# A change to a kernel

A Trainium2 kernel in raw Bass. Each change is traced through the code before it is run; then its result is given, and at the end why.

## The inputs

From the reference program:

~~~python
D_MODEL = 1024
BATCH = 1
SEQ = 256
DEPTH = 2
DEC_BATCH = 8
DEC_SEQ = 8
PAST_LEN = 1024
PAGE_SIZE = 128
F32 = jnp.float32
RMS_EPS = 1e-6
CONV_WIDTH = 4
SSD_HEADS = 8
SSD_HEAD_DIM = 64
SSD_INNER = SSD_HEADS * SSD_HEAD_DIM
SSD_GROUPS = 2
SSD_STATE = 64
SSD_CONV_DIM = SSD_INNER + 2 * SSD_GROUPS * SSD_STATE
SSD_CHUNK = 64
HG_HEADS = 4
HG_KEY = 128
HG_VAL = 128
HG_INNER = HG_HEADS * HG_VAL
HG_CHUNK = 16
MLA_HEADS = 8
MLA_Q_LORA = 256
MLA_KV_LORA = 256
MLA_NOPE = 64
MLA_ROPE = 32
MLA_V = 64
MLA_INNER = MLA_HEADS * MLA_V
ROPE_THETA = 10000.0
Q_BLOCK = 128
LRU_WIDTH = 512
LRU_BLOCKS = 8
LRU_BLOCK_DIM = LRU_WIDTH // LRU_BLOCKS
LRU_C = 8.0
N_BRANCH = 4
BRANCH_WIDTH = 512
IN_SIZES = (SSD_INNER, SSD_CONV_DIM, SSD_HEADS,
            HG_HEADS * HG_KEY, HG_HEADS * HG_KEY, HG_INNER, HG_INNER,
            MLA_Q_LORA, MLA_KV_LORA, MLA_ROPE,
            LRU_WIDTH, LRU_WIDTH,
            N_BRANCH * D_MODEL)
D_IN = sum(IN_SIZES)
MOE_GROUPS = 4
~~~

## The kernel

This version passes the check below. Parts that the changes do not touch are left out, as marked.

~~~python
from contextlib import ExitStack
import concourse.bass as bass
import numpy as np
from concourse import mybir
ALU = mybir.AluOpType
ACT = mybir.ActivationFunctionType
AX = mybir.AxisListType
F32 = mybir.dt.float32
I32 = mybir.dt.int32
U32 = mybir.dt.uint32
P = 128
DEPTH, D, SEQ, NB, TS = 2, 1024, 256, 8, 8
NSAMP = NB * TS
T = SEQ + NSAMP
KD = D // P
NREQ = 1 + NB
# ... lines 17 to 20 left out
NH, HD, NST = 8, 64, 64
# ... lines 22 to 24 left out
NEXP, HID = 32, 256
# ... lines 26 to 28 left out
BIG = 1e30
# ... lines 30 to 32 left out
NDENSE = 40
# ... lines 34 to 39 left out
        self.sem, self.n = sem, 0
    def link(self, eng, ins):
        self.n += 1
        ins.then_inc(self.sem, 1)
        eng.wait_ge(self.sem, self.n)
# ... lines 45 to 55 left out
    return K.nc.scalar.activation(out, total, ACT.Sqrt, bias=K.eps[:, 0:1], scale=1.0 / n)
# ... lines 57 to 62 left out
        mm = pe.matmul(K.ps[32 * q:32 * q + NREQ, bank, :], silu_c, panel[:, q * 512:(q + 1) * 512], start=first, stop=last)
# ... lines 64 to 68 left out
        ins = K.nc.vector.tensor_copy(dst[32 * q:32 * q + NREQ, part, :], K.ps[32 * q:32 * q + NREQ, bank, :])
# ... lines 70 to 72 left out
        ins = K.nc.scalar.copy(dst[32 * q:32 * q + NREQ, 0, :], K.ps[32 * q:32 * q + NREQ, bank, :])
# ... lines 74 to 76 left out
        mm = pe.transpose(K.ps[:, bank, m * P:(m + 1) * P], rows[:, part, m * P:(m + 1) * P], K.ident[:, :])
# ... lines 78 to 85 left out
    return K.nc.vector.scalar_tensor_tensor(out=K.gain[:, n], in0=K.mod[:, 24 * n + 8:24 * n + 16, :], scalar=1.0,
                                            in1=K.cols[:, c:c + 8].unsqueeze(2).to_broadcast([P, 8, NREQ]),
                                            op0=ALU.add, op1=ALU.mult)
def load_in_panel(K, sp, l, n, j, win):
    sp.dma_start(win[:, j], K.d["w_in"][l, n].rearrange("o p k n -> p (o k) n")).then_inc(K.sem(f"in_loaded{j}"), 16)
class Filler:
# ... lines 92 to 94 left out
        self.K, self.l, self.win, self.done, self.copied, self.loaded = K, l, win, 0, 0, IN_SLOTS
# ... lines 96 to 108 left out
    def products(self, pe, count):
        K = self.K
        for _ in range(min(count, self.TILES * KD - self.done)):
            i, k = self.done // KD, self.done % KD
            j = (self.FIRST + i) % IN_SLOTS
            if k == 0:
                pe.wait_ge(K.lsem(f"fl_loaded{j}"), 16 * (i // IN_SLOTS + 1))
                if i >= 2:
                    pe.wait_ge(K.lsem(f"fl_copied{i % 2}"), i // 2)
            mm = pe.matmul(K.ps[:, self.BANKS[i % 2], 0:T], self.win[:, j, k, :], K.h[:, k, :], start=(k == 0), stop=(k == KD - 1))
            if k == KD - 1:
                mm.then_inc(K.lsem("fl_done"), 1)
            self.done += 1
    def copy(self, act, count=1):
        K = self.K
        for _ in range(count):
            i = self.copied
            act.wait_ge(K.lsem("fl_done"), i + 1)
            K.nc.scalar.copy(K.proj[:, self.FIRST + i, :], K.ps[:, self.BANKS[i % 2], 0:T]).then_inc(K.lsem(f"fl_copied{i % 2}"), 1)
            self.copied += 1
# ... lines 129 to 134 left out
def sum_over_partitions(K, pe, out, tiles, start=True):
    for n, tile in enumerate(tiles):
        mm = pe.matmul(out, K.ones[:, :], tile, start=(n == 0), stop=(n == len(tiles) - 1))
# ... lines 138 to 144 left out
def normalise_on_vector(K, dve, link, n, tag, rstd):
    v, s = K.nc.vector, K.sem
    def scale(i):
        v.tensor_tensor(K.h[:, 2 * i:2 * i + 2, :], K.x[:, 2 * i:2 * i + 2, :],
                        rstd.unsqueeze(1).to_broadcast([P, 2, T]), ALU.mult).then_inc(s(tag + "_scaled"), 1)
# ... lines 150 to 211 left out
def projection_stage(K, l, G, win, wmod, F):
# ... lines 213 to 215 left out
    rows, wsm = spare_panel(wmod), wmod[:, 2, 0:KD * (ROPE + NH)].rearrange("p (k c) -> p k c", k=KD)
    dtt = wmod[0:NH, 2, 1024:1024 + 3 * T].rearrange("p (q t) -> p q t", q=3)
    with (K.tile("conv_in", [P, 10, NB, 3], F32) as cin, K.tile("conv_out", [P, 10, NREQ, 3], F32) as cout,
# ... lines 219 to 221 left out
        t = work[:, :].rearrange("p (n h t) -> p n h t", n=3, h=4)
        rstd = work[:, 0:T]
        @block.sync
        def _(sp):
# ... lines 226 to 232 stand in the diff
                load_in_panel(K, sp, l, slice(n, n + 1), n % IN_SLOTS, win)
                k = (n - 3) // IN_SLOTS
                if n == IN_SLOTS * k + 3 and 1 <= k < KD:
                    sp.wait_ge(s("late_used"), k)
                    load_late_mod(K, sp, l, slice(k, k + 1), wmod)
            h0T, h0 = ssd_states(K)
            sp.dma_start(h0T, K.d["ssm_T"][l]).then_inc(s("h0T_loaded"), 16)
            sp.dma_start(h0, K.d["ssm_P"][l]).then_inc(s("h0_loaded"), 16)
            F.load_first(sp)
        @block.tensor
        def _(pe):
# ... lines 244 to 251 left out
            for n in range(NDENSE):
# ... lines 253 to 277 left out
        def _(dve):
# ... lines 279 to 288 left out
            v.tensor_copy(K.dt[:, :], K.ps[ROPE:ROPE + NH, SMALL, 0:T]).then_inc(s("dt_copied"), 1)
# ... lines 290 to 303 left out
        def _(act):
# ... lines 305 to 310 left out
            def evacuate(n0, n1):
                for n in range(n0, n1):
                    act.wait_ge(s("in_tile_done"), n + 1)
                    a.copy(K.proj[:, n, :], K.ps[:, n % BANKS, 0:T]).then_inc(s("in_evacuated"), 1)
# ... lines 315 to 326 left out
            a.activation(dtt[:, 1, :], dtt[:, 0, :], ACT.Exp).then_inc(s("wend_exp"), 1)
# ... lines 328 to 335 left out
def conv_on_vector(K, dve, link, xx, cin, cout):
# ... lines 337 to 346 left out
    v.tensor_copy(cout[:, :, 1:NREQ, :], seg[:, :, :, TS:SEG])
# ... lines 348 to 359 left out
def dt_on_scalar(K, act, link, dtt):
    a, s = K.nc.scalar, K.sem
    act.wait_ge(s("dt_copied"), 1)
    link(a.activation(dtt[:, 0, :], K.dt[:, :], ACT.Identity, bias=K.cols[0:NH, C_DTB:C_DTB + 1]))
    link(a.activation(dtt[:, 1, :], dtt[:, 0, :], ACT.Abs))
    link(a.activation(K.acol[:, :], K.cols[0:NH, C_ALOG:C_ALOG + 1], ACT.Exp))
    link(a.activation(dtt[:, 1, :], dtt[:, 1, :], ACT.Exp, scale=-1.0))
    a.activation(dtt[:, 2, :], dtt[:, 1, :], ACT.Ln, bias=1.0).then_inc(s("dt_ready"), 1)
def dt_on_vector(K, dve, link, dtt):
    v, s = K.nc.vector, K.sem
# ... lines 370 to 378 stand in the diff
    v.tensor_tensor(K.wend[:, :], dtt[:, 1, :], K.dt[:, :], ALU.mult)
def hgrn_gates_on_scalar(K, act, link, G, t, lb):
    a, s, x = K.nc.scalar, K.sem, K.proj[:, HF0:HF0 + 4, :]
    act.wait_ge(s("lb_diff"), 1)
# ... lines 383 to 393 left out
def hgrn_gates_on_vector(K, dve, link, G, t, lb):
    v, s, x = K.nc.vector, K.sem, K.proj[:, HF0:HF0 + 4, :]
    bc = lambda c: c.unsqueeze(2).to_broadcast([P, 4, T])
    v.tensor_tensor(lb[:, 3, :], K.cols[:, C_HG1:C_HG1 + 4], K.cols[:, C_HG0:C_HG0 + 4], ALU.subtract
# ... lines 398 to 414 left out
    link(v.tensor_tensor(t[:, 1], t[:, 1], t[:, 0], ALU.subtract))
    link(v.tensor_tensor(t[:, 1], t[:, 1], t[:, 2], ALU.add))
    for h in range(4):
        v.tensor_tensor_scan(G.b[:, h, :], K.keep[:, :], t[:, 1, h, :], 0.0, ALU.mult, ALU.add)
# ... lines 419 to 422 left out
def ssd_stage(K, l, F):
    nc, s = K.nc, K.sem
    REG = ((0, P, 0, SEQ, 0), (P, P, P, P, SEQ), (SEQ, NSAMP, SEQ, NSAMP, SEQ + P))
    SC = SEQ + P + NSAMP
    ACS_BANKS = (4, 5, 0)
    with ExitStack() as e:
# ... lines 429 to 441 stand in the diff
        block = e.enter_context(nc.Block(no_gpsimd_drain=True))
        XB, BB, CB = K.proj[:, XBC0:XBC0 + 4], K.proj[:, XBC0 + 4], K.proj[:, XBC0 + 5]
        @block.sync
        def _(sp):
            F.load(sp, 7)
            sp.wait_ge(s("ssm_out_ready"), 1)
            sp.dma_start(K.d["o_ssm"][l], hout[:, :, :, :]).then_inc(s("ssm_stored"), 16)
            F.load(sp, 2)
            sp.wait_ge(s("ssm_stored"), 16)
        @block.tensor
        def _(pe):
            for r, (s0, n, _, _, _) in enumerate(REG):
# ... lines 454 to 460 stand in the diff
            for g in range(2):
                for s0, n, t0, m, c0 in REG:
                    mm = pe.matmul(K.ps[0:n, 4 + g, c0:c0 + m], BB[64 * g:64 * g + 64, s0:s0 + n],
# ... lines 464 to 473 stand in the diff
            pe.wait_ge(s("ssd_c_pad"), 1)
            for n in range(2):
                for j in range(4):
                    for g in range(2):
                        half = slice(64 * g, 64 * g + 64)
                        mm = pe.matmul(K.ps[32 * j:32 * j + 32, g, n * 256:(n + 1) * 256], c_pad[half, 4 * n + j, :],
# ... lines 480 to 506 stand in the diff
                for r in range(2):
# ... lines 508 to 520 stand in the diff
        @block.vector
        def _(dve):
            v, link = nc.vector, lambda ins: K.vc.link(dve, ins)
            link(v.memset(c_pad, 0.0))
            v.tensor_copy(c_pad[:, :, 0:TS], CB[:, SEQ:T].rearrange("p (b t) -> p b t", t=TS)).then_inc(s("ssd_c_pad"), 1)
            v.memset(cbm[:, :, :], 0.0)
            v.memset(E[:, :, :], 0.0)
# ... lines 528 to 532 left out
            v.tensor_copy(bT[:, 0:2, :].rearrange("p r n -> p (r n)"), K.ps[:, 3, 0:2 * P])
            v.tensor_copy(bT[0:NSAMP, 2, :], K.ps[0:NSAMP, 3, 2 * P:3 * P])
            v.tensor_copy(rT[:, 0:2].rearrange("p r q h -> p (r q h)"), K.ps[:, 3, 3 * P:3 * P + 6 * NH])
            link(v.tensor_copy(rT[0:NSAMP, 2].rearrange("p q h -> p (q h)"), K.ps[0:NSAMP, 3, 3 * P + 6 * NH:3 * P + 9 * NH]))
            dve.sem_inc(s("ssd_tm_read"), 1)
            for out, q in ((xdt, 1), (xw, 2)):
                for r in range(3):
                    ins = v.tensor_tensor(out[:, r].rearrange("p (h d) -> p h d", h=NH),
                                          xT[:, r].rearrange("p (h d) -> p h d", h=NH),
                                          rT[:, r, q, :].unsqueeze(2).to_broadcast([P, NH, HD]), ALU.mult)
# ... lines 543 to 550 stand in the diff
                v.tensor_tensor(cbm[:, g, 0:SEQ + P], K.ps[:, 4 + g, 0:SEQ + P], K.causal[:, 0:SEQ + P], ALU.mult)
                link(v.tensor_tensor(cbm[0:NSAMP, g, SEQ + P:SC], K.ps[0:NSAMP, 4 + g, SEQ + P:SC],
                                     K.causal[0:NSAMP, SEQ + P:SC], ALU.mult))
# ... lines 554 to 567 stand in the diff
                link(v.tensor_tensor(K.proj[:, Z0 + q, SEQ:T], K.proj[:, Z0 + q, SEQ:T], yi[:, q, :], ALU.add))
# ... lines 569 to 575 stand in the diff
                    ins = v.tensor_scalar(E[0:n, h % 2, c0:c0 + m], K.ps[0:n, ACS_BANKS[h % 3], t0:t0 + m], rT[0:n, r, 0, h:h + 1],
                                          0.0, ALU.subtract, ALU.min)
                ins.then_inc(s("ssd_seg"), 1)
                if h >= 1:
# ... lines 580 to 600 stand in the diff
            for q in range(4):
# ... lines 602 to 612 stand in the diff
            act.wait_ge(s("ssd_carried"), 1)
            for g in range(2):
                a.copy(carried[:, g].rearrange("p n c -> p (n c)"), K.ps[:, g, :]).then_inc(s("ssd_carried_copied"), 1)
            F.copy(act, 3)
            for h in range(NH):
                act.wait_ge(s("ssd_seg"), h + 1)
                a.activation(E[:, h % 2, :], E[:, h % 2, :], ACT.Exp).then_inc(s("ssd_E"), 1)
                if h in (3, 5, 7):
                    F.copy(act)
# ... lines 622 to 635 stand in the diff
    TILES = ((0, P), (P, P), (SEQ, NSAMP))
    with (K.tile("u_hg_D", [P, 3, 4, T], F32) as Dk, K.tile("hg_mask", [P, len(HG_LEVELS) - 1, T], I32) as mask,
          nc.Block(no_gpsimd_drain=True) as block):
        q = K.proj[:, HQ0:HQ0 + 4, :]
# ... lines 640 to 644 left out
        def halves(ap, L):
# ... lines 646 to 649 left out
            if L <= TS:
                return w[:, :, 0:L // 2], w[:, :, L // 2:L], w[:, :, L // 2 - 1:L // 2].to_broadcast([P, 4 * T // L, L // 2])
            return (w[:, :, :, 0:L // 2], w[:, :, :, L // 2:L],
                    w[:, :, :, L // 2 - 1:L // 2].to_broadcast([P, 4, SEQ // L, L // 2]))
# ... lines 654 to 664 left out
        def _(dve):
            v, link = nc.vector, lambda ins: K.vc.link(dve, ins)
            link(v.memset(G.A[:, :, SEQ:T], 0.0))
            def decays(n):
                L = HG_LEVELS[n]
# ... lines 670 to 672 left out
                v.tensor_tensor(d2, b2, ref, ALU.subtract).then_inc(s("hg_seg"), 1)
            def weights(n):
                L = HG_LEVELS[n]
# ... lines 676 to 711 left out
        def _(act):
            for n, L in enumerate(HG_LEVELS):
# ... lines 714 to 716 left out
                if n >= 1:
                    F.copy(act, 2 if n == 1 else n % 2)
        @block.tensor
        def _(pe):
            for h in range(4):
                for r, (t0, n) in enumerate(TILES):
                    mm = pe.matmul(gram(3, h, r), G.k[:, h, t0:t0 + n], q[:, h, t0:t0 + n], start=True, stop=True)
            mm.then_inc(s("hg_gram"), 1)
            F.products(pe, 16)
            for n, L in enumerate(HG_LEVELS):
                F.products(pe, 3)
# ... lines 728 to 731 left out
                for h in range(4):
# ... lines 733 to 735 left out
                    for r, (t0, w) in enumerate(TILES[:3 if L <= TS else 2]):
                        mm = pe.matmul(gram(3 * (n % 2), h, r), W[:, h, t0:t0 + w], W[:, h, t0:t0 + w],
                                       start=True, stop=True)
                mm.then_inc(s("hg_gram"), 1)
def hgrn_output_stage(K, l, G, F):
    nc, s = K.nc, K.sem
    REG = ((0, P), (P, P), (SEQ, NSAMP))
    with ExitStack() as e:
        sb = lambda n, sh: e.enter_context(K.tile("t_" + n, sh, F32))
# ... lines 745 to 751 stand in the diff
        O = K.proj[:, HQ0:HQ0 + 4, :]
        @block.sync
        def _(sp):
            for h in range(4):
                if h >= 2:
                    sp.wait_ge(s("hg_state_ready"), h - 1)
                sp.dma_start(s0[:, h % 2], K.d["hgrn"][l, h]).then_inc(s(f"hg_s0_loaded{h % 2}"), 16)
# ... lines 759 to 768 left out
        def _(dve):
# ... lines 770 to 780 left out
            v.tensor_tensor(prompt(kw), G.b[:, :, SEQ - 1:SEQ].to_broadcast([P, 4, SEQ]), prompt(G.b), ALU.subtract)
            v.tensor_tensor(sample(kw), bS[:, :, :, TS - 1:TS].to_broadcast([P, 4, NB, TS]), bS, ALU.subtract
# ... lines 783 to 786 left out
            for n, (dst, sig) in enumerate(((vT, "hg_vT"), (kwT, "hg_kwT"))):
                dve.wait_ge(s("hg_tm"), n + 1)
                v.tensor_copy(dst[:, 0:2].rearrange("p r h c -> p r (h c)"), K.ps[:, 0 + 3 * n:2 + 3 * n, :])
                v.tensor_copy(dst[0:NSAMP, 2].rearrange("p h c -> p (h c)"), K.ps[0:NSAMP, 2 + 3 * n, :]).then_inc(s(sig), 1)
            dve.wait_ge(s("hg_vT"), 1)
# ... lines 792 to 799 stand in the diff
                link(v.tensor_tensor(sout[:, h % 2, 1:NREQ], s0[:, h % 2], be[:, h].unsqueeze(2).to_broadcast([P, NB, P]), ALU.mult))
                dve.wait_ge(s("hg_o"), h + 1)
                B = 2 * (h % 2)
                v.tensor_copy(O[:, h, :], K.ps[:, B, 0:T]).then_inc(s("hg_o_copied"), 1)
                dve.wait_ge(s("hg_state"), h + 1)
                v.tensor_copy(sout[:, h % 2, 0], K.ps[:, B + 1, 2 * P:3 * P])
                so = sout[:, h % 2, 1:NREQ].rearrange("p (a b) n -> p a (b n)", a=2)
                v.tensor_tensor(so, so, K.ps[:, 4:6, :], ALU.add).then_inc(s("hg_state_ready"), 1)
# ... lines 808 to 811 left out
        def _(act):
# ... lines 813 to 821 left out
            F.copy(act, 2)
            for h in range(4):
                act.wait_ge(s("hg_carried"), h + 1)
                a.copy(carried[:, h % 2].rearrange("p n c -> p (n c)"), K.ps[:, 2 * (h % 2) + 1, 0:2 * P]
                       ).then_inc(s("hg_carried_copied"), 1)
                if h >= 2:
                    F.copy(act)
# ... lines 829 to 835 left out
        def _(pe):
# ... lines 837 to 846 left out
            F.products(pe, 8)
# ... lines 848 to 853 left out
            for h in range(4):
                B = 2 * (h % 2)
                F.products(pe, 4)
# ... lines 857 to 860 left out
                for b in range(NB):
                    r0, c0 = 32 * (b % 4), P * (b // 4)
                    mm = pe.matmul(K.ps[r0:r0 + 32, B + 1, c0:c0 + P], q_pad[:, h, b, :], s0[:, h % 2, b], start=True, stop=True)
                mm.then_inc(s("hg_carried"), 1)
                o = K.ps[:, B, :]
                pe.matmul(o[:, 0:P], vT[:, 0, h], G.A[:, h, 0:P], start=True, stop=True)
                pe.matmul(o[:, P:SEQ], vT[:, 0, h], G.A01[:, h], start=True, stop=False)
                pe.matmul(o[:, P:SEQ], vT[:, 1, h], G.A[:, h, P:SEQ], start=False, stop=True)
                pe.matmul(o[:, SEQ:T], vT[0:NSAMP, 2, h], G.A[0:NSAMP, h, SEQ:T], start=True, stop=False)
                pe.wait_ge(s("hg_carried_copied"), h + 1)
                for n in range(2):
                    mm = pe.matmul(o[:, SEQ + n * 32:SEQ + (n + 1) * 32], carried[:, h % 2, n], K.row_select[:, :],
                                   start=False, stop=(n == 1))
                mm.then_inc(s("hg_o"), 1)
                pe.matmul(K.ps[:, B + 1, 2 * P:3 * P], kwT[:, 0, h], vT[:, 0, h], start=True, stop=False)
                pe.matmul(K.ps[:, B + 1, 2 * P:3 * P], kwT[:, 1, h], vT[:, 1, h], start=False, stop=True)
                pe.wait_ge(s("hg_vm"), h + 1)
# ... lines 878 to 885 stand in the diff
            F.products(pe, 8)
            sum_of_squares(3)
            F.products(pe, 8)
LN_FLOOR = 1e-18
LOG_LN_FLOOR = -41.44653167389282
def lru_gates_on_scalar(K, act, link, U):
# ... lines 892 to 895 left out
    for n in range(8):
        dst, c0, c = (U.r, C_BR, n) if n < 4 else (U.i, C_BI, n - 4)
        act.wait_ge(s("lru_gates"), n + 1)
        a.activation(dst[:, c], K.ps[:, 3 + n % 2, 0:T], ACT.Sigmoid, bias=K.cols[:, c0 + c:c0 + c + 1]
# ... lines 900 to 911 left out
def lru_log_decay(K, dve, link, U):
# ... lines 913 to 918 left out
    v.tensor_tensor(U.r, U.r, U.soft[:, 3].unsqueeze(2).to_broadcast([P, 4, T]), ALU.mult).then_inc(s("lru_loga"), 1)
# ... lines 920 to 940 left out
def lru_scan(K, dve, link, U):
    v, s = K.nc.vector, K.sem
    row = lambda ap: ap.rearrange("p c t -> p (c t)")
    link(v.tensor_tensor_scan(row(U.X), row(U.r), row(U.t[:, :, :]), 0.0, ALU.mult, ALU.add))
    v.tensor_copy(U.out[:, :, 0:1], U.X[:, :, SEQ - 1:SEQ])
    v.tensor_copy(U.out[:, :, 1:NREQ], sample(U.X)[:, :, :, TS - 1]).then_inc(s("lru_out_ready"), 1)
# ... lines 947 to 950 left out
def mla_project_stage(K, l, A, F):
    nc, s = K.nc, K.sem
    with ExitStack() as e:
        sb = lambda n, sh: e.enter_context(K.tile("t_" + n, sh, F32))
# ... lines 955 to 957 left out
        U = Core()
        U.w, U.t = sb("lru_w", [P, 2, 4, P]), sb("lru_t", [P, 4, T])
        U.soft, U.h0, U.out = sb("lru_soft", [P, 4, 4]), sb("lru_h0", [P, 4, NB]), sb("lru_out", [P, 4, NREQ])
# ... lines 961 to 1025 left out
        def _(act):
            a, link = nc.scalar, lambda ins: K.ac.link(act, ins)
            act.dma_start(U.w[:, :, :, :], K.d["lru_w"][l]).then_inc(s("lru_w_loaded"), 16)
            act.dma_start(U.h0[:, :, :], K.d["lru_state"][l]).then_inc(s("lru_h0_loaded"), 16)
            act.wait_ge(s("mla_ss"), 1)
            root_of_mean(K, rstd[:, :, :], K.ps[:, 0:2, 0:T], 256).then_inc(s("mla_root"), 1)
            def copy_absorbed(heads):
                for h in heads:
                    act.wait_ge(s("q_abs_done"), h + 1)
                    a.copy(A.qa[:, :, h, :], K.ps[:, 2 + 2 * (h % 2):4 + 2 * (h % 2), 0:T]).then_inc(s("q_abs_copied"), 1)
# ... lines 1036 to 1097 left out
def mla_prompt_stage(K, l, A, F):
# ... lines 1099 to 1102 left out
    with K.tile("pr_stat", [P, 4, 4, 4], F32) as st, nc.Block(no_gpsimd_drain=True) as block:
# ... lines 1104 to 1180 left out
        def _(dve):
            v, link = nc.vector, lambda ins: K.vc.link(dve, ins)
            def less_maximum(n, g):
                q = 2 * n + g
                dve.wait_ge(s("pr_scores"), q + 1)
                own = scores(n, g, n)
# ... lines 1187 to 1240 left out
def page_numbers(K, eng, n, columns=slice(0, NPAGE)):
# ... lines 1242 to 1252 left out
def mla_sample_stage(K, l, A, F):
    nc, s = K.nc, K.sem
    NK, PAIRS, HALF = PAST + NSAMP, NB // 2, NPAGE // 2
    PER_HALF = 16 * 2 * HALF
    SCORES, OWN, OUT, TURNED = (1, 0), 2, 3, (4, 5)
    with ExitStack() as e:
        sb = lambda n, sh: e.enter_context(K.tile("t_" + n, sh, F32))
# ... lines 1260 to 1268 left out
        rows = lambda r: slice(r * NSAMP, (r + 1) * NSAMP)
# ... lines 1270 to 1283 left out
        def _(pe):
            def query(b, c):
                return qa_b[:, c, b] if c < 2 else qr_b[0][:, b]
            def score_own(n):
                for c in range(3):
                    own = K.proj[:, KVD0 + c, SEQ:T] if c < 2 else K.krope[:, SEQ:T]
# ... lines 1290 to 1347 left out
        def _(dve):
# ... lines 1349 to 1374 left out
            def store_o(n):
                dve.wait_ge(s("sa_o_turned"), n + 1)
                for r in range(2):
                    t0 = SEQ + (2 * n + r) * TS
# ... lines 1379 to 1540 left out
def residual(K, dve, src, tmp, g, m, read, count):
# ... lines 1542 to 1544 left out
    v.tensor_tensor(tmp[:, SEQ:T].rearrange("p (b t) -> p b t", t=TS), src[:, SEQ:T].rearrange("p (b t) -> p b t", t=TS),
                    K.mod[:, g, 1:NREQ].unsqueeze(2).to_broadcast([P, NB, TS]), ALU.mult).then_inc(read, 1)
    dve.wait_ge(read, count)
    return v.tensor_tensor(K.x[:, m, SEQ:T], K.x[:, m, SEQ:T], tmp[:, SEQ:T], ALU.add)
def router_stage(K, l, R):
    nc, s = K.nc, K.sem
    with ExitStack() as e:
        sb = lambda n, sh: e.enter_context(K.tile("t_" + n, sh, F32))
# ... lines 1553 to 1556 left out
        total, LT, rows = sb("rt_total", [1, 2 + MAX_PASS]), sb("rt_LT", [36, T]), sb("rt_rows", [P, 1, 512])
        block = e.enter_context(nc.Block(no_gpsimd_drain=True))
        REG = ((0, P), (P, P), (SEQ, NSAMP))
# ... lines 1560 to 1568 left out
        def _(pe):
            def turn_h(r):
                t0, n = REG[r]
# ... lines 1572 to 1603 left out
        def _(dve):
# ... lines 1605 to 1619 left out
            G, E = L[:, :, 0:4], L[:, :, 4:36].rearrange("p r (g e) -> p r g e", g=4)
# ... lines 1621 to 1655 left out
        def _(act):
# ... lines 1657 to 1660 left out
            def store_h(r):
                t0, n = REG[r]
# ... lines 1663 to 1666 left out
                act.dma_start(K.d["h_rows"][t0:t0 + n], hT[0:n, r, :]).then_inc(K.lsem("h_stored"), 16)
# ... lines 1668 to 1679 left out
def experts_stage(K, l, R, turn):
    nc, s = K.nc, K.sem
    PAIRS, QUADS, AHEAD = NEXP // 2, NEXP // 4, SLOTS // 2
    X, LIST, GU, HT, DN = 0, 2, 4, 5, 6
    with ExitStack() as e_:
        sb = lambda n, sh, dt=F32: e_.enter_context(K.tile("t_" + n, sh, dt))
# ... lines 1686 to 1689 left out
        slot, token, row = sb("ex_slot", [P, 4, PAIRS]), sb("ex_token", [P, PAIRS], U32), sb("ex_row", [P, PAIRS], U32)
# ... lines 1691 to 1733 left out
        def _(pe):
            def turn_x(p, half):
# ... lines 1736 to 1739 left out
                for k in range(4):
                    c0 = (4 * half + k) * P
# ... lines 1742 to 1844 left out
        def _(act):
            a = nc.scalar
            def copy_x(p):
                act.wait_ge(s("x_turned0"), p + 1)
                a.copy(xf[:, 0:4, :].rearrange("p k c -> p (k c)"), K.ps[:, X, :]).then_inc(s("xf_ready0"), 1)
            copy_x(0)
            for p in range(PAIRS):
# ... lines 1852 to 1860 left out
                a.copy(y[:, p % 2, 512:D], K.ps[:, DN + 1, :]).then_inc(s("y_high"), 1)
def combine_stage(K, l, R):
    nc, s = K.nc, K.sem
    yr = R.w_down[:, :, :, :].rearrange("p j a b -> p (j a b)")[:, 0:6 * D].rearrange("p (n r c) -> p n r c", n=2, r=3)
    REG, g, st = ((0, P), (P, P), (SEQ, NSAMP)), R.g, R.st
# ... lines 1866 to 1869 left out
    with K.tile("u_cb_tmp", [P, 2, KD, P], F32) as tmp, nc.Block(no_gpsimd_drain=True) as block:
        @block.sync
        def _(sp):
            for r, (t0, n) in enumerate(REG):
                sp.dma_start(yr[0:n, 0, r, :], K.d["rows"][t0:t0 + n]).then_inc(s(f"rows_loaded{r}"), 16)
        @block.vector
        def _(dve):
# ... lines 1877 to 1883 left out
            def onto_state(r):
                t0, n = REG[r]
# ... lines 1886 to 1906 left out
        def _(act):
            for r, (t0, n) in enumerate(REG):
                act.dma_start(yr[0:n, 1, r, :], K.d["rows"][T + t0:T + t0 + n]).then_inc(s(f"rows_loaded{r}"), 16)
            nc.scalar.activation(g[:, 3], g[:, 2], ACT.Exp)
            nc.scalar.activation(st[:, 4], st[:, 3], ACT.Exp).then_inc(s("cb_exp"), 1)
            for r, (t0, n) in enumerate(REG):
                act.wait_ge(s("x_ready"), r + 1)
                nc.scalar.activation(K.h[:, :, t0:t0 + n], K.x[:, :, t0:t0 + n], ACT.Square).then_inc(s("x_squared"), 1)
# ... lines 1915 to 1992 left out
def build(nc, d, n_pool):
    K = Core()
    K.nc, K.d, K.n_pool = nc, d, n_pool
    with ExitStack() as ctx:
        def sb(name, shape, dt=F32):
            return ctx.enter_context(nc.sbuf_tensor("s_" + name, shape, dt))
# ... lines 1999 to 2006 left out
        def end_phase(layer_too):
# ... lines 2008 to 2015 left out
            K.vc, K.ac = Chain(sem("dve_step")), Chain(sem("act_step"))
        K.sem, K.lsem = sem, layer_sems.get
        K.tile = lambda name, shape, dt=F32, **where: nc.sbuf_tensor(f"{name}_{K.layer}", shape, dt, **where)
        K.ps = ctx.enter_context(nc.psum_tensor("ps", [P, 8, 512], F32))
        K.x, K.wide = sb("x", [P, KD, T]), sb("proj_and_h", [P, NPROJ + KD, T])
        K.proj, K.h = K.wide[:, 0:NPROJ, :], K.wide[:, NPROJ:NPROJ + KD, :]
        K.krope = sb("krope", [P, T])
        K.cols, K.mod, K.gain = sb("cols", [P, NCOLS]), sb("mod", [P, 48, NREQ]), sb("gain", [P, 2, 8, NREQ])
        K.silu_c, K.fin, K.table = sb("silu_c", [P, KD, NREQ]), sb("fin", [P, KD]), sb("table", [1, NB * NPAGE], I32)
        consts = {}
        for name, arr in constants().items():
            if name in ("mask", "selhead", "selpair"):
                continue
            consts[name] = sb("k_" + name, list(arr.shape))
        K.ident, K.ones, K.causal, K.keep = (consts[n] for n in ("ident", "ones", "causal", "keep"))
        K.ownb, K.own = (consts[n] for n in ("ownb", "own"))
        K.cos, K.sin, K.sin_turned, K.turn, K.eye = (consts[n] for n in ("cos", "sin", "sin_turned", "turn", "eye"))
        K.row_select, K.eps, K.later, K.iota, K.slot, K.first_slot, K.token = (consts[n] for n in ("row_select", "eps", "later", "iota", "slot", "first_slot", "token"))
        K.consts_loaded = ctx.enter_context(nc.semaphore("consts_loaded"))
# ... lines 2035 to 2045 left out
        for l in range(DEPTH):
            K.layer, K.last = l, l == DEPTH - 1
            K.vc, K.ac = Chain(sem("dve_step")), Chain(sem("act_step"))
            of_merge = ExitStack()
            with K.tile("w_in_tiles", [P, IN_SLOTS, KD, P], F32) as win:
                F = Filler(K, l, win)
                with ExitStack() as e:
                    G = Core()
# ... lines 2054 to 2061 stand in the diff
                    G.A = e.enter_context(K.tile("hg_A", [P, 4, T], F32))
                    G.A01 = e.enter_context(K.tile("u_hg_A01", [P, 4, P], F32))
                    G.eye = K.eye
                    hgrn_scores_stage(K, l, G, F)
# ... lines 2066 to 2087 left out
            with ExitStack() as e:
                R = Core()
# ... lines 2090 to 2097 left out
                R.row = e.enter_context(K.tile("rt_row", [P, 3, NEXP], F32))
# ... lines 2099 to 2110 left out
def whole(t):
    return t[tuple(slice(None) for _ in t.shape)]
def constants():
    f = np.float32
    i, j = np.arange(P)[:, None], np.arange(P)[None, :]
# ... lines 2116 to 2124 left out
    selhead = np.zeros((NH, NH, P), f)
    selpair = np.zeros((NH, 4, P), f)
    for h in range(NH):
        selhead[h, h, :] = 1
        selpair[h, h // 2, 64 * (h % 2):64 * (h % 2) + 64] = 1
# ... lines 2130 to 2136 stand in the diff
    ang = (pos[None, :] * inv[:, None]).astype(f)
    cos, sin = (np.concatenate([g(ang), g(ang)]).astype(f) for g in (np.cos, np.sin))
    sin_turned = np.concatenate([-sin[:half], sin[half:]])
    turn = np.zeros((ROPE, ROPE), f)
# ... lines 2141 to 2145 left out
    for t0, n in ((0, P), (P, P), (SEQ, NSAMP)):
        a, b = i[:n], j[:, :n]
        eye[:n, t0:t0 + n] = a == b
        for q, L in enumerate(HG_LEVELS[:-1]):
            mask[:n, q, t0:t0 + n] = (a // L == b // L) & (a % L < L // 2) & (b % L >= L // 2)
    later = np.where(j > i, f(-BIG), f(0)).astype(f)
    own = np.full((P, NB // 2, NSAMP), -BIG, f)
    for b in range(NB):
        for h in range(MH):
            for t in range(TS):
                own[(b % 2) * NSAMP + h * TS + t, b // 2, b * TS:b * TS + t + 1] = 0
    iota = np.tile(np.arange(8, dtype=f), (P, 1))
    n = np.arange(CAP)
    slot = np.tile(np.argsort(8 * (n % 8) + (n + n // 8) % 8).astype(f), (P, 1))
    first_slot = np.tile(np.arange(NEXP, dtype=f) * CAP, (P, 1))
    token = i + np.array([[1, P + 1, SEQ + 1]], f)
    return dict(token=token.astype(f), row_select=row_select, eps=np.full((P, 1), EPS, f), ident=np.eye(P, dtype=f), ones=np.ones((P, P), f), causal=causal, selhead=selhead, selpair=selpair,
                keep=keep, ownb=ownb, cos=cos, sin=sin, sin_turned=sin_turned, turn=turn, eye=eye, mask=mask, later=later, own=own, iota=iota, slot=slot,
                first_slot=first_slot)
OUTS = {"o_y": (P, KD, T), "o_conv": (DEPTH, P, 10, NREQ, 3), "o_ssm": (DEPTH, P, 4, NREQ, NST),
        "o_hgrn": (DEPTH, 4, P, NREQ, P), "o_ckv": (DEPTH, P, 2, T), "o_krope": (DEPTH, ROPE, T),
        "o_lru": (DEPTH, P, 4, NREQ)}
SCRATCH = {"rows": ((2 * T, D), F32), "h_rows": ((T, D), F32)}
def lay_out(w):
# ... lines 2170 to 2177 left out
    rows = lambda a: a.reshape(Lr, -1, P).transpose(0, 2, 1)
# ... lines 2179 to 2200 left out
    S = A["state_ssm"]
# ... lines 2202 to 2205 left out
    C, R = A["cache_kv_latent"], A["cache_k_rope"]
# ... lines 2207 to 2214 left out
    U = A["mla_w_ukv"].reshape(Lr, 256, MH, 128)
# ... lines 2216 to 2245 left out
    return tuple(np.ascontiguousarray(a) for a in res)
# ... lines 2247 to 2259 left out
~~~

## The check

Each version is built for the chip and then run in the instruction-level simulator with its race detector on. The run must end, and the outputs must be finite and agree with the reference within bounds. A version can fail by a data race, a semaphore race, a deadlock, NaN or inf, wrong values, a read of memory that it has not written, or a refusal by the build. The simulator fills memory that was never written with NaN and refuses most reads of bytes that still belong to an earlier tile.

## Change 1, to the kernel above

~~~diff
--- before.py
+++ after.py
@@ -226,7 +226,8 @@
             for j in range(IN_SLOTS):
                 load_in_panel(K, sp, l, slice(j, j + 1), j, win)
             load_late_mod(K, sp, l, slice(0, 1), wmod)
-            sp.dma_start(K.selhead[:, :, :], K.d["k_selhead"]).then_inc(s("sel_loaded"), 16)
+            for r in range(2):
+                sp.dma_start(K.selhead[32 * r:32 * r + NH, :, :], K.d["k_selhead"]).then_inc(s("sel_loaded"), 16)
             sp.dma_start(K.selpair[:, :, :], K.d["k_selpair"]).then_inc(s("sel_loaded"), 16)
             for n in range(IN_SLOTS, NDENSE):
                 sp.wait_ge(s("in_tile_done"), n - IN_SLOTS + 1)
@@ -370,9 +371,9 @@
     dve.wait_ge(s("dt_ready"), 1)
     link(v.scalar_tensor_tensor(out=K.dt[:, :], in0=dtt[:, 0, :], scalar=0.0, in1=dtt[:, 2, :], op0=ALU.max, op1=ALU.add))
     link(v.tensor_scalar(dtt[:, 2, :], K.dt[:, :], K.acol[:, 0:1], -1.0, ALU.mult, ALU.mult))
-    link(v.tensor_tensor_scan(K.acs[:, :], K.keep[0:NH, :], dtt[:, 2, :], 0.0, ALU.mult, ALU.add))
-    v.tensor_tensor(dtt[:, 0, 0:SEQ], K.acs[:, SEQ - 1:SEQ].to_broadcast([NH, SEQ]), K.acs[:, 0:SEQ], ALU.subtract)
-    ac = K.acs[:, SEQ:T].rearrange("p (b t) -> p b t", t=TS)
+    link(v.tensor_tensor_scan(K.acs[0:NH, :], K.keep[0:NH, :], dtt[:, 2, :], 0.0, ALU.mult, ALU.add))
+    v.tensor_tensor(dtt[:, 0, 0:SEQ], K.acs[0:NH, SEQ - 1:SEQ].to_broadcast([NH, SEQ]), K.acs[0:NH, 0:SEQ], ALU.subtract)
+    ac = K.acs[0:NH, SEQ:T].rearrange("p (b t) -> p b t", t=TS)
     v.tensor_tensor(dtt[:, 0, SEQ:T].rearrange("p (b t) -> p b t", t=TS),
                     ac[:, :, TS - 1:TS].to_broadcast([NH, NB, TS]), ac, ALU.subtract).then_inc(s("wend_arg"), 1)
     dve.wait_ge(s("wend_exp"), 1)
@@ -429,13 +430,14 @@
         sb = lambda n, sh: e.enter_context(K.tile("t_" + n, sh, F32))
         xT, bT, rT = sb("ssd_xT", [P, 3, 512]), sb("ssd_bT", [P, 3, P]), sb("ssd_rT", [P, 3, 3, NH])
         xdt, xw = sb("ssd_xdt", [P, 3, 512]), sb("ssd_xw", [P, 3, 512])
-        bmask = sb("ssd_bmask", [NSAMP, 2, NB, NST])
+        bmask = sb("ssd_bmask", [NSAMP, 2, NB // 2, NST])
         cbm = sb("ssd_cbm", [P, 2, SC])
-        E, M = sb("ssd_E", [P, 2, SC]), sb("ssd_M", [P, 2, SC])
+        E, M = sb("ssd_E", [P, 2, SC]), sb("ssd_M", [P, 4, SC])
         h0T, h0 = ssd_states(K)
         hout = sb("ssd_hout", [P, 4, NREQ, NST])
         ep = sb("ssd_ep", [P, 4, NSAMP])
-        carried = sb("ssd_carried", [P, 2, 2, 256])
+        carried = K.proj[:, NDENSE + 10:NDENSE + 14, :].rearrange("p n t -> p (n t)")[:, 0:1024].rearrange(
+            "p (g n c) -> p g n c", g=2, n=2)
         zs, rstd = K.proj[:, HF0:HF0 + 4, :], K.proj[:, NPROJ - 3, :]
         c_pad = K.proj[:, NPROJ - 2, 0:NB * 32].rearrange("p (b t) -> p b t", b=NB)
         yi = K.proj[:, NPROJ - 1, 0:4 * NSAMP].rearrange("p (q t) -> p q t", q=4)
@@ -454,7 +456,7 @@
                 for c in range(4):
                     mm = pe.transpose(K.ps[0:n, r, c * P:(c + 1) * P], XB[:, c, s0:s0 + n], K.ident[:, :])
                 mm = pe.transpose(K.ps[0:n, 3, r * P:(r + 1) * P], BB[:, s0:s0 + n], K.ident[:, :])
-                for q, row in enumerate((K.acs, K.dt, K.wend)):
+                for q, row in enumerate((K.acs[0:NH, :], K.dt, K.wend)):
                     c0 = 3 * P + (r * 3 + q) * NH
                     mm = pe.transpose(K.ps[0:n, 3, c0:c0 + NH], row[:, s0:s0 + n], K.ident[0:NH, 0:NH])
             mm.then_inc(s("ssd_tm"), 1)
@@ -464,10 +466,10 @@
                                    CB[64 * g:64 * g + 64, t0:t0 + m], start=True, stop=True)
             mm.then_inc(s("ssd_cb"), 1)
             F.products(pe, 10)
-            pe.wait_ge(s("sel_loaded"), 32)
+            pe.wait_ge(s("sel_loaded"), 48)
             pe.wait_ge(s("ssd_tm_read"), 1)
             for q in range(4):
-                mm = pe.matmul(K.ps[:, 3, q * NSAMP:(q + 1) * NSAMP], K.selpair[:, q, :], K.acs[:, SEQ:T],
+                mm = pe.matmul(K.ps[:, 3, q * NSAMP:(q + 1) * NSAMP], K.selpair[:, q, :], K.acs[0:NH, SEQ:T],
                                start=True, stop=True)
             mm.then_inc(s("ssd_acspair"), 1)
             pe.wait_ge(s("h0T_loaded"), 16)
@@ -480,27 +482,29 @@
                                        h0T[half, 4 * n + j, :], start=True, stop=True)
             mm.then_inc(s("ssd_carried"), 1)
             F.products(pe, 14)
-            def spread_acs(h):
-                if h >= 3:
-                    pe.wait_ge(s("ssd_seg"), h - 2)
-                pe.matmul(K.ps[:, ACS_BANKS[h % 3], 0:T], K.selhead[:, h, :], K.acs[:, :], start=True, stop=True
-                          ).then_inc(s("ssd_acsb"), 1)
+            def spread_acs(q):
+                if q:
+                    pe.wait_ge(s("ssd_seg"), 2 * q - 1)
+                for h in (2 * q, 2 * q + 1):
+                    rows = slice(32 * (h % 2), 32 * (h % 2) + NH)
+                    mm = pe.matmul(K.ps[:, ACS_BANKS[h % 3], 0:T], K.selhead[rows, h, :], K.acs[rows, :], start=True, stop=True)
+                mm.then_inc(s("ssd_acsb"), 1)
             pe.wait_ge(s("ssd_cbm"), 1)
-            for h in range(2):
-                spread_acs(h)
+            pe.wait_ge(s("acs_twice"), 1)
+            spread_acs(0)
             pe.wait_ge(s("ssd_carried_copied"), 2)
-            spread_acs(2)
+            spread_acs(1)
             pe.wait_ge(s("ssd_ep"), 1)
             for q in range(4):
                 for n in range(2):
                     mm = pe.matmul(K.ps[:, 3, q * NSAMP + n * 32:q * NSAMP + (n + 1) * 32],
                                    carried[:, q // 2, n, (q % 2) * P:(q % 2 + 1) * P], K.row_select[:, :], start=True, stop=True)
             mm.then_inc(s("ssd_inter"), 1)
-            for h in range(NH):
-                F.products(pe, 3)
-                ssd_y(K, pe, h, REG, xdt, M)
-                if h + 3 < NH:
-                    spread_acs(h + 3)
+            for q in range(NH // 2):
+                F.products(pe, 6)
+                ssd_y(K, pe, q, REG, xdt, M)
+                if q + 2 < NH // 2:
+                    spread_acs(q + 2)
             pe.wait_ge(s("ssd_xw"), 1)
             for q in range(4):
                 g = q // 2
@@ -508,13 +512,16 @@
                     mm = pe.matmul(K.ps[:, 3, q * NST:(q + 1) * NST], xw[:, r, q * P:(q + 1) * P],
                                    bT[:, r, 64 * g:64 * g + 64], start=(r == 0), stop=(r == 1))
             mm.then_inc(s("ssd_state_p"), 1)
-            for q in range(4):
-                g = q // 2
-                if q >= 2:
-                    F.products(pe, 4)
-                    pe.wait_ge(s("ssd_state_used"), q - 1)
-                pe.matmul(K.ps[:, 4 + q % 2, :], xw[0:NSAMP, 2, q * P:(q + 1) * P],
-                          bmask[:, g].rearrange("p b n -> p (b n)"), start=True, stop=True).then_inc(s("ssd_state"), 1)
+            for g in range(2):
+                if g:
+                    F.products(pe, 8)
+                    pe.wait_ge(s("ssd_state_used"), 1)
+                for q in range(2):
+                    for j in range(2):
+                        own, c0 = slice(32 * j, 32 * j + 32), (2 * g + q) * P
+                        mm = pe.matmul(K.ps[:, 4 + j, 256 * q:256 * q + 256], xw[own, 2, c0:c0 + P],
+                                       bmask[own, g].rearrange("p b n -> p (b n)"), start=True, stop=True)
+                mm.then_inc(s("ssd_state"), 1)
             pe.wait_ge(s("ssd_sq"), 1)
             sum_over_partitions(K, pe, K.ps[:, 0, 0:T], [zs[:, q, :] for q in range(4)]).then_inc(s("ssd_ss"), 1)
             F.products(pe, 16)
@@ -543,8 +550,8 @@
                 if q == 1:
                     ins.then_inc(s("ssd_tm_copied"), 1)
             for g in range(2):
-                ins = v.tensor_tensor(bmask[:, g], bT[0:NSAMP, 2, 64 * g:64 * g + 64].unsqueeze(1).to_broadcast([NSAMP, NB, NST]),
-                                      K.ownb[:, :].unsqueeze(2).to_broadcast([NSAMP, NB, NST]), ALU.mult)
+                ins = v.tensor_tensor(bmask[:, g], bT[0:NSAMP, 2, 64 * g:64 * g + 64].unsqueeze(1).to_broadcast([NSAMP, NB // 2, NST]),
+                                      K.ownb[:, :].unsqueeze(2).to_broadcast([NSAMP, NB // 2, NST]), ALU.mult)
             ins.then_inc(s("ssd_xw"), 1)
             dve.wait_ge(s("ssd_cb"), 1)
             for g in range(2):
@@ -554,14 +561,14 @@
             dve.sem_inc(s("ssd_cbm"), 1)
             def decayed(h):
                 dve.wait_ge(s("ssd_E"), h + 1)
-                if h >= 2:
-                    dve.wait_ge(s("ssd_y"), h - 1)
-                v.tensor_tensor(M[:, h % 2, :], E[:, h % 2, :], cbm[:, h // 4, :], ALU.mult).then_inc(s("ssd_M"), 1)
+                if h >= 4:
+                    dve.wait_ge(s("ssd_y"), h // 2 - 1)
+                v.tensor_tensor(M[:, h % 4, :], E[:, h % 2, :], cbm[:, h // 4, :], ALU.mult).then_inc(s("ssd_M"), 1)
             def carried_y():
                 dve.wait_ge(s("ssd_inter"), 1)
                 link(v.tensor_tensor(yi, K.ps[:, 3, 0:4 * NSAMP].rearrange("p (q t) -> p q t", q=4), ep[:, :, :], ALU.mult))
             def pair_y(q):
-                dve.wait_ge(s("ssd_y"), 2 * q + 2)
+                dve.wait_ge(s("ssd_y"), q + 1)
                 link(v.scalar_tensor_tensor(out=K.proj[:, Z0 + q, :], in0=XB[:, q, :],
                                             scalar=K.cols[:, C_DSK + q:C_DSK + q + 1], in1=K.ps[:, 1 + q % 2, 0:T],
                                             op0=ALU.mult, op1=ALU.add))
@@ -569,7 +576,7 @@
                 v.tensor_tensor(K.proj[:, Z0 + q, :], K.proj[:, Z0 + q, :], zs[:, q, :], ALU.mult).then_inc(s("ssd_pair"), 1)
             dve.wait_ge(s("ssd_zs"), 1)
             for h in range(NH):
-                dve.wait_ge(s("ssd_acsb"), h + 1)
+                dve.wait_ge(s("ssd_acsb"), h // 2 + 1)
                 if h >= 2:
                     dve.wait_ge(s("ssd_M"), h - 1)
                 for r, (s0, n, t0, m, c0) in enumerate(REG):
@@ -580,21 +587,24 @@
                     decayed(h - 1)
                 if h == 2:
                     carried_y()
-                if h >= 3 and h % 2:
-                    pair_y(h // 2 - 1)
+                if h in (4, 6):
+                    pair_y(h // 2 - 2)
             decayed(NH - 1)
+            pair_y(2)
             pair_y(3)
             dve.wait_ge(s("ssd_pair"), 4)
             v.tensor_tensor(zs, K.proj[:, Z0:Z0 + 4, :], K.proj[:, Z0:Z0 + 4, :], ALU.mult).then_inc(s("ssd_sq"), 1)
             dve.wait_ge(s("h0_loaded"), 16)
             dve.wait_ge(s("ssd_state_p"), 1)
             link(v.tensor_copy(hout[:, :, 0, :], K.ps[:, 3, 0:4 * NST].rearrange("p (q n) -> p q n", q=4)))
-            for q in range(4):
-                end = ep[:, q, :].rearrange("p (b t) -> p b t", t=TS)[:, :, TS - 1:TS].to_broadcast([P, NB, NST])
-                link(v.tensor_tensor(hout[:, q, 1:NREQ, :], h0[:, q], end, ALU.mult))
-                dve.wait_ge(s("ssd_state"), q + 1)
-                v.tensor_tensor(hout[:, q, 1:NREQ, :], hout[:, q, 1:NREQ, :],
-                                K.ps[:, 4 + q % 2, :].rearrange("p (b n) -> p b n", b=NB), ALU.add
+            for g in range(2):
+                for q in (2 * g, 2 * g + 1):
+                    end = ep[:, q, :].rearrange("p (b t) -> p b t", t=TS)[:, :, TS - 1:TS].to_broadcast([P, NB, NST])
+                    ins = v.tensor_tensor(hout[:, q, 1:NREQ, :], h0[:, q], end, ALU.mult)
+                link(ins)
+                dve.wait_ge(s("ssd_state"), g + 1)
+                so = hout[:, 2 * g:2 * g + 2, 1:NREQ, :].rearrange("p q (j b) n -> p q j (b n)", j=2)
+                v.tensor_tensor(so, so, K.ps[:, 4:6, :].rearrange("p j (q c) -> p q j c", q=2), ALU.add
                                 ).then_inc(s("ssd_state_used"), 1)
             dve.wait_ge(s("ssd_root"), 1)
             link(v.reciprocal(rstd, rstd))
@@ -602,11 +612,12 @@
                 v.scalar_tensor_tensor(out=K.proj[:, Z0 + q, :], in0=K.proj[:, Z0 + q, :],
                                        scalar=K.cols[:, C_SSDN + q:C_SSDN + q + 1], in1=rstd,
                                        op0=ALU.mult, op1=ALU.mult)
-            dve.wait_ge(s("ssd_state_used"), 4)
+            dve.wait_ge(s("ssd_state_used"), 2)
             dve.sem_inc(s("ssm_out_ready"), 1)
         @block.scalar
         def _(act):
             a = nc.scalar
+            a.copy(K.acs[32:32 + NH, :], K.acs[0:NH, :]).then_inc(s("acs_twice"), 1)
             a.activation(zs, K.proj[:, Z0:Z0 + 4, :], ACT.Silu).then_inc(s("ssd_zs"), 1)
             act.wait_ge(s("ssd_acspair"), 1)
             a.activation(ep[:, :, :].rearrange("p q t -> p (q t)"), K.ps[:, 3, 0:4 * NSAMP], ACT.Exp).then_inc(s("ssd_ep"), 1)
@@ -622,14 +633,15 @@
             act.wait_ge(s("ssd_ss"), 1)
             root_of_mean(K, rstd, K.ps[:, 0, 0:T], 512).then_inc(s("ssd_root"), 1)
             F.copy(act, 3)
-def ssd_y(K, pe, h, REG, xdt, M):
-    q, s = h // 2, K.sem
-    if h % 2 == 0 and q >= 2:
+def ssd_y(K, pe, q, REG, xdt, M):
+    s = K.sem
+    if q >= 2:
         pe.wait_ge(s("ssd_pair"), q - 1)
-    pe.wait_ge(s("ssd_M"), h + 1)
+    pe.wait_ge(s("ssd_M"), 2 * q + 2)
     for r, (s0, n, t0, m, c0) in enumerate(REG):
-        mm = pe.matmul(K.ps[64 * (h % 2):64 * (h % 2) + 64, 1 + q % 2, t0:t0 + m], xdt[0:n, r, h * HD:(h + 1) * HD],
-                       M[0:n, h % 2, c0:c0 + m], start=(r != 1), stop=(r != 0))
+        for h in (2 * q, 2 * q + 1):
+            mm = pe.matmul(K.ps[64 * (h % 2):64 * (h % 2) + 64, 1 + q % 2, t0:t0 + m], xdt[0:n, r, h * HD:(h + 1) * HD],
+                           M[0:n, h % 4, c0:c0 + m], start=(r != 1), stop=(r != 0))
     mm.then_inc(s("ssd_y"), 1)
 def hgrn_scores_stage(K, l, G, F):
     nc, s = K.nc, K.sem
@@ -745,7 +757,7 @@
         vT, kwT = sb("hg_vT", [P, 3, 4, P]), sb("hg_kwT", [P, 3, 4, P])
         kw, q_pad = K.proj[:, HF0:HF0 + 4, :], sb("hg_q_pad", [P, 4, NB, 32])
         qe, carried = q_pad[:, :, :, 0:TS], sb("hg_carried", [P, 2, 2, P])
-        vm, s0 = sb("hg_vm", [NSAMP, 2, NB, P]), sb("hg_s0", [P, 2, NB, P])
+        vm, s0 = sb("hg_vm", [NSAMP, 2, NB // 2, P]), sb("hg_s0", [P, 2, NB, P])
         sout = sb("hg_sout", [P, 2, NREQ, P])
         be, rstd = sb("hg_be", [P, 4, NB]), sb("hg_rstd", [P, 4, T])
         block = e.enter_context(nc.Block(no_gpsimd_drain=True))
@@ -792,8 +804,8 @@
             for h in range(4):
                 if h >= 2:
                     dve.wait_ge(s("hg_state"), h - 1)
-                v.tensor_tensor(vm[:, h % 2], vT[0:NSAMP, 2, h].unsqueeze(1).to_broadcast([NSAMP, NB, P]),
-                                K.ownb[:, :].unsqueeze(2).to_broadcast([NSAMP, NB, P]), ALU.mult).then_inc(s("hg_vm"), 1)
+                v.tensor_tensor(vm[:, h % 2], vT[0:NSAMP, 2, h].unsqueeze(1).to_broadcast([NSAMP, NB // 2, P]),
+                                K.ownb[:, :].unsqueeze(2).to_broadcast([NSAMP, NB // 2, P]), ALU.mult).then_inc(s("hg_vm"), 1)
                 dve.wait_ge(s(f"hg_s0_loaded{h % 2}"), 16 * (h // 2 + 1))
                 if h >= 2:
                     dve.wait_ge(s(f"hg_stored{h % 2}"), 16 * (h // 2))
@@ -878,8 +890,9 @@
                 if h >= 1:
                     pe.wait_ge(s("hg_state_ready"), h)
                 for j in range(2):
-                    mm = pe.matmul(K.ps[:, 4 + j, :], kwT[0:NSAMP, 2, h],
-                                   vm[:, h % 2, 4 * j:4 * j + 4].rearrange("p b n -> p (b n)"), start=True, stop=True)
+                    own = slice(32 * j, 32 * j + 32)
+                    mm = pe.matmul(K.ps[:, 4 + j, :], kwT[own, 2, h], vm[own, h % 2].rearrange("p b n -> p (b n)"),
+                                   start=True, stop=True)
                 mm.then_inc(s("hg_state"), 1)
                 if h >= 1:
                     sum_of_squares(h - 1)
@@ -2054,8 +2067,8 @@
                     G.b, G.k = (e.enter_context(K.tile(n, [P, 4, T], F32)) for n in ("hg_b", "hg_k"))
                     with ExitStack() as of_ssd:
                         rows = lambda n, sh: of_ssd.enter_context(K.tile(n, sh, F32))
-                        K.dt, K.acs, K.wend, K.acol = rows("dt", [NH, T]), rows("acs", [NH, T]), rows("wend", [NH, T]), rows("acol", [NH, 1])
-                        K.selhead, K.selpair = rows("selhead", [NH, NH, P]), rows("selpair", [NH, 4, P])
+                        K.dt, K.acs, K.wend, K.acol = rows("dt", [NH, T]), rows("acs", [32 + NH, T]), rows("wend", [NH, T]), rows("acol", [NH, 1])
+                        K.selhead, K.selpair = rows("selhead", [32 + NH, NH, P]), rows("selpair", [NH, 4, P])
                         with K.tile("w_mod_panels", [P, 3, 2048], F32) as wmod:
                             projection_stage(K, l, G, win, wmod, F)
                         ssd_stage(K, l, F)
@@ -2130,7 +2143,7 @@
     keep = np.ones((P, T), f)
     keep[:, 0] = 0
     keep[:, SEQ::TS] = 0
-    ownb = (np.arange(NSAMP)[:, None] // TS == np.arange(NB)[None, :]).astype(f)
+    ownb = (np.arange(NSAMP)[:, None] // TS % (NB // 2) == np.arange(NB // 2)[None, :]).astype(f)
     pos = np.concatenate([np.arange(SEQ), PAST + np.arange(NSAMP) % TS]).astype(f)
     half = ROPE // 2
     inv = (f(10000.0) ** (-np.arange(half, dtype=f) * f(2.0) / f(ROPE))).astype(f)
~~~

### Trace

1. Hunks in order.
- `selhead` loaded twice (partitions 0:8, 32:40); `sel_loaded` gets three DMAs.
- `dt_on_vector` uses `K.acs[0:NH]`.
- `bmask` [64,2,4,64]; `M` four slots; `carried` moves into `K.proj` rows 50:54.
- Transpose source `K.acs[0:NH]`; wait `sel_loaded` 48; selpair matmul on `K.acs[0:NH]`.
- `spread_acs(q)` issues two heads, banks `ACS_BANKS[h % 3]`, one `ssd_acsb` increment; new wait `acs_twice`.
- PE loop over pairs q; `ssd_y` per pair.
- State matmuls per g, banks 4 and 5, rows `own`; `ssd_state`, `ssd_state_used` count 2.
- `bmask` product with NB // 2.
- `decayed`, `pair_y`, the `ssd_acsb` wait, `pair_y` placement.
- `hout` update per g; final wait 2.
- ACT copy of `acs` to partitions 32:40.
- `ssd_y` body interleaves two heads.
- HGRN `vm` [64,2,4,128], matmuls on `own`.
- Tiles `acs`, `selhead` get 40 partitions; `ownb` becomes [64,4].

2. `sel_loaded`: three DMAs of 16 give 48; PE waits 48, the full total, so all three have landed. Destinations are disjoint.

3. `acs` rows 32:40: written only by `a.copy(K.acs[32:32 + NH, :], K.acs[0:NH, :])`, which increments `acs_twice`; PE waits on it before `spread_acs(0)`. The source rows come from the scan in `projection_stage`, an earlier block; the PE transposes read them at the start of this block without a wait, so the block boundary is the ordering. Operands start at partitions 0 and 32, single input, SBUF. Its neighbour, the Silu into `zs`, touches other bytes. Rows 8:32 are never read.

4. `spread_acs` banks, (4, 5, 0): h0→4, h1→5, h2→0, h3→4, h4→5, h5→0, h6→4, h7→5. Within each call the two row tiles (0 and 32) go to different banks: (4,5), (0,4), (5,0), (4,5). The Trainium skill, TensorE page, states that matmuls complete in program order, so the single increment covers both.
- q=0: banks 4, 5 held the CB scores; `ssd_cbm` is waited. 
- q=1: bank 0 freed by `ssd_carried_copied` 2; bank 4 held h0; wait `ssd_seg` 2q−1 = 1 means h0 was read.
- q=2: bank 5 (h1), bank 0 (h2); wait 3 covers h2.
- q=3: bank 4 (h3), bank 5 (h4); wait 5 covers h4.
DVE reads head h after `ssd_acsb` h//2+1: h3 needs 2, given by q=1. All bank reuses close.

5. Can the new order deadlock? PE: spread0, spread1 (seg 1), inter, y0 (M 2), spread2 (seg 3), y1 (M 4), spread3 (seg 5), y2 (pair 1, M 6), y3 (pair 2, M 8). DVE: h0; h1, `decayed(0)`; h2 (acsb 2), `decayed(1)` → M 2, `carried_y` (inter); h3, M 3; h4 needs acsb 3, which follows y0 (M 2, given) and seg 3 (given); `decayed(3)` → M 4; `pair_y(0)` needs `ssd_y` 1. h5: `decayed(4)` needs `ssd_y` 1. h6 needs acsb 4: y1 needs M 4, seg 5 came at h4; `decayed(5)` → M 6, `pair_y(1)` needs y 2. h7: `decayed(6)` needs y 2; `decayed(7)` y 2; `pair_y(2)` y 3 needs pair 1 and M 6; `pair_y(3)` y 4 needs pair 2 and M 8. No cycle among these.

6. Filler counts: PE products 10, 14, then 4×6 = 24 (was 8×3), 8 (was 4+4), 16; total 72 unchanged. Products wait at tile i for the copy of tile i−2. With tile numbers from the stage start: after 24, tiles 0–2 done; ACT copies 3 before the h loop, needing only those. q=0: products 24–29 start tile 3 (needs copy 1). q=1: 30–35 start tile 4 (copy 2). q=2: 36–41 start tile 5 at 40, needing copy 3, made by ACT after h3's Exp, which needs seg 4 and tile 3 done at product 31: given. ACT's copy after h5 needs tile 4 done (product 39), in the q=2 batch after spread3; ACT's E6 follows it, needed for M 7 and y3, later than that batch. Copy after h7 needs tile 5 (product 47), in the q=3 batch before y3; M 8 needs E7, which precedes that copy. Tile 6 at product 48 needs copy 4. The offset of `F.done` at entry is left out; the trace takes 9 tiles copied 3+3+3 against 72 products as aligned.

7. `M` slots: `decayed(4)` overwrites slot 0, read by y0: wait 4//2−1 = 1. h5 slot 1: wait 1. h6, h7 slots 2, 3, read by y1: wait 2. `E` reuse keeps `ssd_M` h−1. Every slot is written whole before its read.

8. `ssd_y` accumulation: bank 1+q%2, even head on partitions 0:64, odd on 64:128. r0 starts, r1 accumulates on columns 128:256, r2 starts on 256:320. The Trainium skill, PSUM page, states that a first matmul clears bits only in the quadrants it writes, so the odd head's start leaves the even head's bits. Bank reuse: y2 on bank 1 waits pair 1; y3 on bank 2 waits pair 2; y0 on bank 1 follows `ssd_carried_copied` 2.

9. `carried`: rows 50:54 hold 1280 floats, 1024 used. `c_pad`, `yi`, `rstd` sit at NPROJ−3..−1. IN_SIZES before the gate block give 4+6+16+4+8 = 38 tiles, so with 40 dense tiles the filler writes rows from `FIRST` upward; if `FIRST` is 40, this stage writes tiles 0–8, rows 40:49, below 50. `FIRST` and `NPROJ` are left out. Writer: ACT copy, then `ssd_carried_copied` 2 before the PE read; the last read precedes later stages' filler copies.

10. State matmuls: banks 4, 5 last read by DVE at h6, h7; y3 waited M 8, and `decayed(7)` follows E7, which follows seg 8. Order: (q0,j0) bank 4, (q0,j1) bank 5, (q1,j0) bank 4, (q1,j1) bank 5. Each row tile keeps its own bank; columns 0:256 and 256:512 are each a single start/stop matmul, so cleared bits harm nothing. Is the change from bank 5, row tile 32 (h7), or bank 4 a clash? Bank 4 was row tile 0 for h6, bank 5 row tile 32 for h7, both long read. g=1 waits `ssd_state_used` 1.

11. Values: token t belongs to batch t//8; rows 32j:32j+32 hold batches 4j..4j+3; `ownb` column is batch mod 4. Bank 4+j column 256q + 64b+n is batch 4j+b of pair 2g+q. `so` is [p,q,j,(b n)], the PSUM view "p j (q c) -> p q j c": matching, three free dims, (b n) contiguous 256, one PSUM input. One `link` after both products covers them, same-engine increments being in order on the FIFO queue. `ssm_out_ready` follows count 2.

12. HGRN: bank 4+j gets batches 4j..4j+3, 512 columns; `so` "(a b)" with a=2 matches. Waits unchanged.

13. Space: `M` +3584 B, `carried` −4096 B, `bmask` −2048 B, `vm` shrinks; net smaller.

14. No fault follows from the printed lines. The riskiest new access is the ACT write into `carried` in `K.proj` rows 50:54, closed against its reader by `pe.wait_ge(s("ssd_carried_copied"), 2)` and dependent on unseen row constants; next is bank 4 in `spread_acs(1)`, closed by `ssd_seg` 1. The forecast is a pass.

Verdict before the run: it passes the check (chance of passing: 77 in 100).

### Result

The version passed the check. It also gave the right result on a Trainium2 chip.

## Why change 1 passed

A near version failed with a data race:

~~~text
PsumBankConflict: PSUM bank conflict (core 0): DVE READ(ps) and the earlier PE WRITE(ps) both use PSUM bank 4, partitions 0-31, and nothing orders them: the earlier instruction is PE instruction #593 and engine DVE is only synchronized with PE instructions through #592.
Prior Instruction I-1665 :  PE Matmult out=[dt.float32@ps_set+2304:[[4096, 128], [1, 256]]] in=[dt.float32@t_ssd_bmask_0_set:[[512, 32], [1, 256]], dt.float32@t_ssd_xw_0_set+1152:[[1536, 32], [1, 128]]] start_tensor_calc=True stop_tensor_calc=True tile_size=(32, 128) tile_position=(0, 0) 
[cut]
~~~

From that version to this one (the hunks that bear on the fault; one other is left out):

~~~diff
--- before.py
+++ after.py
@@ -513,13 +513,13 @@
                                    bT[:, r, 64 * g:64 * g + 64], start=(r == 0), stop=(r == 1))
             mm.then_inc(s("ssd_state_p"), 1)
-            for q in range(4):
-                g = q // 2
-                if q >= 2:
-                    F.products(pe, 4)
-                    pe.wait_ge(s("ssd_state_used"), q - 1)
-                for j in range(2):
-                    own = slice(32 * j, 32 * j + 32)
-                    mm = pe.matmul(K.ps[:, 4 + j, 256 * (q % 2):256 * (q % 2) + 256], xw[own, 2, q * P:(q + 1) * P],
-                                   bmask[own, g].rearrange("p b n -> p (b n)"), start=True, stop=True)
+            for g in range(2):
+                if g:
+                    F.products(pe, 8)
+                    pe.wait_ge(s("ssd_state_used"), 1)
+                for q in range(2):
+                    for j in range(2):
+                        own, c0 = slice(32 * j, 32 * j + 32), (2 * g + q) * P
+                        mm = pe.matmul(K.ps[:, 4 + j, 256 * q:256 * q + 256], xw[own, 2, c0:c0 + P],
+                                       bmask[own, g].rearrange("p b n -> p (b n)"), start=True, stop=True)
                 mm.then_inc(s("ssd_state"), 1)
             pe.wait_ge(s("ssd_sq"), 1)
@@ -598,10 +598,12 @@
             dve.wait_ge(s("ssd_state_p"), 1)
             link(v.tensor_copy(hout[:, :, 0, :], K.ps[:, 3, 0:4 * NST].rearrange("p (q n) -> p q n", q=4)))
-            for q in range(4):
-                end = ep[:, q, :].rearrange("p (b t) -> p b t", t=TS)[:, :, TS - 1:TS].to_broadcast([P, NB, NST])
-                link(v.tensor_tensor(hout[:, q, 1:NREQ, :], h0[:, q], end, ALU.mult))
-                dve.wait_ge(s("ssd_state"), q + 1)
-                so = hout[:, q, 1:NREQ, :].rearrange("p (j b) n -> p j (b n)", j=2)
-                v.tensor_tensor(so, so, K.ps[:, 4:6, 256 * (q % 2):256 * (q % 2) + 256], ALU.add
+            for g in range(2):
+                for q in (2 * g, 2 * g + 1):
+                    end = ep[:, q, :].rearrange("p (b t) -> p b t", t=TS)[:, :, TS - 1:TS].to_broadcast([P, NB, NST])
+                    ins = v.tensor_tensor(hout[:, q, 1:NREQ, :], h0[:, q], end, ALU.mult)
+                link(ins)
+                dve.wait_ge(s("ssd_state"), g + 1)
+                so = hout[:, 2 * g:2 * g + 2, 1:NREQ, :].rearrange("p q (j b) n -> p q j (b n)", j=2)
+                v.tensor_tensor(so, so, K.ps[:, 4:6, :].rearrange("p j (q c) -> p q j c", q=2), ALU.add
                                 ).then_inc(s("ssd_state_used"), 1)
             dve.wait_ge(s("ssd_root"), 1)
~~~

The tightest place is the state update in PSUM banks 4 and 5. With `K.ps[:, 4 + j, 256 * q:256 * q + 256]`, every pair writes both banks. The Trainium skill, PSUM page, states that two engines on one bank and quadrant collide even at disjoint columns.

This version puts one `mm.then_inc(s("ssd_state"), 1)` after all four matmuls of a group. `dve.wait_ge(s("ssd_state"), g + 1)` therefore starts the read after them. `pe.wait_ge(s("ssd_state_used"), 1)` holds the second group until that read ends.

The near version incremented `ssd_state` per pair and waited only `if q >= 2`. Pair 1 had no wait, so its writes to columns 256:512 were unordered against the DVE add on columns 0:256.

The message matches. I-1665 writes `ps_set+2304` = 4×512+256, which is bank 4, column 256. It reads `ssd_xw` at 1152 = 2×512+128, so q = 1, and `tile_position=(0, 0)` gives j = 0. DVE is synchronized only through #592. The reader's line is cut, but the code fixes it. A DVE read of bank 4 that is ordered after the matmul just before #593, and not after #593 itself, is the add for q = 0 behind `ssd_state` 1; the add for q = 1 waits for `ssd_state` 2, which covers #593.

The same `q - 1` wait was safe in the original kernel because `4 + q % 2` gave consecutive pairs different banks. No chip run of the near version is shown.

The trace in hindsight. Step 10 came closest to the deciding place: it quoted the g=1 wait on `ssd_state_used`. It did not test the DVE read against writes to the other half of the same bank, which the single `ssd_state` increment per group closes. Step 14 ranked `carried` and `spread_acs(1)` above that access. Step 9 rested on the left-out `FIRST` and `NPROJ`, guessed `FIRST` = 40, and left 38 tiles against `NDENSE = 40` unresolved. Step 6 assumed the filler's entry offset. Step 3 rested on the unseen block boundary. The pass and the correct chip result settle those doubts for these inputs.

To carry over. When a change moves successive matmul results from alternating PSUM banks into column halves of shared banks, recheck the ready and used counts by bank. The reader must be ordered after every write into the banks and quadrants it reads, and the next writes into them must be ordered after that read.
